# A change to a kernel

A Trainium2 kernel in raw Bass. Each change is traced through the code before it is run; then its result is given, and at the end why.

## The inputs

From the reference program:

~~~python
D_MODEL = 1024
BATCH = 1
SEQ = 512
DEPTH = 2
DEC_BATCH = 8
DEC_SEQ = 1
PAST_LEN = 4096
PAGE_SIZE = 128
N_MIXERS = 2
N_ML = (DEPTH + 1) // 2
N_GD = DEPTH // 2
N_MEM = 256
D_FF = 2816
FFN_RES = 0.5
EPS = 1e-6
ML_HEADS = 4
ML_DV = D_MODEL // ML_HEADS
ML_DQK = ML_DV // 2
ML_CHUNK = 64
ML_PROJ = 2 * ML_HEADS * ML_DQK + 2 * D_MODEL + 2 * ML_HEADS
GD_HEADS = 8
GD_DK = 128
GD_DV = D_MODEL // GD_HEADS
GD_CONV = 4
GD_CHUNK = 64
GD_QKV = 2 * GD_HEADS * GD_DK + GD_HEADS * GD_DV
GD_PROJ = GD_QKV + GD_HEADS * GD_DV + 2 * GD_HEADS
XA_HEADS = 4
XA_DH = D_MODEL // XA_HEADS
kernel_name = 'hybrid_mlstm_gdn_macaron_memory_step'
~~~

The reference program's inputs, by name, type and shape:

~~~text
x_prompt: float32 [1, 512, 1024]
x_sample: float32 [8, 1, 1024]
mem_prompt: float32 [1, 256, 1024]
cache_mem_k: float32 [2, 8, 256, 4, 256]
cache_mem_v: float32 [2, 8, 256, 4, 256]
state_mlstm_C: float32 [1, 8, 4, 128, 256]
state_mlstm_n: float32 [1, 8, 4, 128]
state_mlstm_m: float32 [1, 8, 4]
state_gdn_S: float32 [1, 8, 8, 128, 128]
state_gdn_conv: float32 [1, 8, 3, 3072]
g_ffn1: float32 [2, 1024]
ffn1_w_gate: float32 [2, 1024, 2816]
ffn1_w_up: float32 [2, 1024, 2816]
ffn1_w_down: float32 [2, 2816, 1024]
g_mix: float32 [2, 1024]
ml_w_in: float32 [1, 1024, 3080]
ml_b_i: float32 [1, 4]
ml_b_f: float32 [1, 4]
ml_g_head: float32 [1, 1024]
ml_w_out: float32 [1, 1024, 1024]
gd_w_in: float32 [1, 1024, 4112]
gd_conv_w: float32 [1, 4, 3072]
gd_a_log: float32 [1, 8]
gd_dt_bias: float32 [1, 8]
gd_g_out: float32 [1, 128]
gd_w_out: float32 [1, 1024, 1024]
g_xattn: float32 [2, 1024]
g_mem: float32 [2, 1024]
xa_w_q: float32 [2, 1024, 1024]
xa_w_k: float32 [2, 1024, 1024]
xa_w_v: float32 [2, 1024, 1024]
xa_w_o: float32 [2, 1024, 1024]
g_ffn2: float32 [2, 1024]
ffn2_w_gate: float32 [2, 1024, 2816]
ffn2_w_up: float32 [2, 1024, 2816]
ffn2_w_down: float32 [2, 2816, 1024]
g_final: float32 [1024]
~~~

## The kernel

This version passes the check below. Parts that the changes do not touch are left out, as marked.

~~~python
from contextlib import ExitStack, contextmanager
import concourse.bass as bass
from concourse import mybir
ALU = mybir.AluOpType
ACT = mybir.ActivationFunctionType
AX = mybir.AxisListType
F32 = mybir.dt.float32
F32R = mybir.dt.float32r
BF16 = mybir.dt.bfloat16
P = 128
D = 1024
KC = D // P
LP = 512
NS = 8
T = LP + NS
TH = T // 2
FF = 2816
FC = FF // P
FH = FC // 2
NTG = 5
TG = T // NTG
NMEM = 256
MT = NMEM // P
XH = 4
# ... lines 25 to 27 left out
GH = 8
EPS = 1e-6
TB = LP // P
# ... lines 31 to 33 left out
        self.eng, self.sem, self.base, self.k, self.i, self.per = eng, sem, 0, 0, None, 0
    def link(self, ins):
        self.k += 1
        ins.then_inc(self.sem, 1)
        n = self.base + self.k
        self.eng.wait_ge(self.sem, n if self.i is None else self.i * self.per + n)
    @contextmanager
    def loop(self, count, per):
        self.base, self.k, self.per = self.base + self.k, 0, per
# ... lines 43 to 46 left out
        self.base, self.k, self.i = self.base + count * per, 0, None
class Steps:
    def __init__(self, sem, names):
        self.sem, self.n, self.at = sem, len(names), {x: k + 1 for k, x in enumerate(names)}
        assert len(self.at) == self.n
        self.told = 0
    def done(self, ins, *name, r=0):
        assert self.told % self.n + 1 == self.at[name], (name, self.told)
        self.told += 1
        ins.then_inc(self.sem, 1)
    def wait(self, eng, *name, r=0):
        eng.wait_ge(self.sem, r * self.n + self.at[name])
def halves(ap):
    return ap.rearrange("p (a b) -> p a b", a=2)
def program(nc, a, o):
    with ExitStack() as ctx:
        def sb(name, shape, dt=F32):
            return ctx.enter_context(nc.sbuf_tensor(name, shape, dt))
        def sem(name):
            return ctx.enter_context(nc.semaphore(name))
        x = sb("x", [P, KC, T])
        base_xg = nc.sbuf_base
        xg_hi = sb("xg_hi", [P, KC, T], F32R)
        xg_lo = sb("xg_lo", [P, KC, T], F32R)
        fg = nc.alloc_sbuf_tensor_at("fg", [P, KC, T], F32, offset=base_xg)
        base_raw = nc.sbuf_base
        raw = sb("raw", [P, 4, FH * P])
        w_hi = sb("w_hi", [P, 2, FH * P], F32R)
        w_lo = sb("w_lo", [P, 2, FH * P], F32R)
        base_R = nc.sbuf_base
        R = sb("R", [P, T])
        ssq = sb("ssq", [P, T])
        base_sq = nc.sbuf_base
        sq = sb("sq", [P, 2, T])
        base_tmp = nc.sbuf_base
        tmp = sb("tmp", [P, 3, T + 4])
# ... lines 83 to 85 left out
        ident = sb("ident", [P, P])
# ... lines 87 to 91 left out
        cols = sb("cols", [P, 97])
        convw = sb("convw", [P, 96])
        msq = sb("msq", [TG, NTG])
        rtok = sb("rtok", [TG, NTG])
# ... lines 96 to 99 left out
        base = nc.sbuf_base
# ... lines 101 to 114 left out
        AT_HID, AT_T = 12288, room - 2 * 4 * 4 * TH * 4
        assert AT_HID + FC * T * 4 <= AT_T
        wS = nc.alloc_sbuf_tensor_at("wS", [P, 4, 4, P], F32, offset=base)
        wq7 = nc.alloc_sbuf_tensor_at("wq7", [P, 2, 4, P], F32R, offset=base + 8192)
        hid = nc.alloc_sbuf_tensor_at("hid", [P, FC, T], F32, offset=base + AT_HID)
        hid_lo = nc.alloc_sbuf_tensor_at("hid_lo", [P, FC, T], F32R, offset=base + AT_HID)
        Bf = nc.alloc_sbuf_tensor_at("Bf", [P, KC, T], F32, offset=base + AT_HID + 4 * T * 4)
# ... lines 122 to 127 stand in the diff
        def hid_high():
            at_t = lambda t, k: base + AT_T + t * 4 * TH * 4 + (k // 2) * 4 * 4 * TH * 4 + (k % 2) * T * 4
            at = ([base + T * 4 * k for k in range(3)] + [at_t(0, k) for k in range(4)] + [at_t(3, k) for k in range(4)]
                  + [base_keep + 400 * 4, base + 6240, base + 6240 + T * 4]
                  + [at_t(1, k) for k in range(4)] + [at_t(2, k) for k in range(4)])
            return [nc.alloc_sbuf_tensor_at(f"hid_hi{n}", [P, T], F32R, offset=p) for n, p in enumerate(at)]
        hid_hi = hid_high()
        ACC = ctx.enter_context(nc.psum_tensor("ACC", [P, 4, 512], F32))
        M = ctx.enter_context(nc.psum_tensor("M", [P, 4, 512], F32))
        w_in = [sem(f"w_in{s}") for s in range(4)]
        w_hi_done = sem("w_hi_done")
        w_split = sem("w_split")
        mm_done = sem("mm_done")
        acc_free = sem("acc_free")
# ... lines 142 to 152 left out
        t_b = sem("t_b")
# ... lines 154 to 157 left out
        xg_hi_done = sem("xg_hi_done")
        xg_ready = sem("xg_ready")
        sq_done = sem("sq_done")
        ssq_added = sem("ssq_added")
        nrm_tok = sem("nrm_tok")
        nrm_ms = sem("nrm_ms")
        nrm_pow = sem("nrm_pow")
        nrm_bc = sem("nrm_bc")
# ... lines 166 to 168 left out
        ins_done = sem("ins_done")
# ... lines 170 to 175 left out
        def gcol(name, c):
            return cols[:, vec_at[name] + c:vec_at[name] + c + 1]
# ... lines 178 to 203 left out
        def ffn(which, l, gain_after):
# ... lines 205 to 214 left out
            dp = phase(f"ffn{which}_{l}_down", "down", 2 * KC, FH, down, gain=gain_after, res=n_res[0], factor=0.5,
                       ff=n_ff[0])
# ... lines 217 to 228 left out
        ML_QK, ML_V, ML_O = [phase(name, "proj", 8, KC, by4(cols_src(a["ml_w_in"][0][:, at * P:(at + 8) * P])),
                                   norm=n_norm[0] if at == 0 else None, n0=at)
# ... lines 231 to 260 left out
        xin_s = put("xin_s", [NS, D])
        vec_in = put("vec_in", [97, P])
        conv_in = put("conv_in", [96, P])
# ... lines 264 to 361 left out
        xs = keep[:, 0:264].rearrange("p (n t) -> p n t", n=24)
# ... lines 363 to 374 left out
        def pe_unit(pe, ph, j, i, extra=None, apart=True):
# ... lines 376 to 381 left out
            first, last = (j % 2 == 0, j % 2 == 1) if ph.per_tile == 2 else (True, True)
# ... lines 383 to 390 left out
            for n, (k, these) in enumerate(order):
                wh = w_hi[:, slot, k * P:(k + 1) * P]
                wl = w_lo[:, slot, k * P:(k + 1) * P]
# ... lines 394 to 407 left out
        def pe_norm_tok(pe, r):
            pe.wait_ge(ssq_added, (KC - 1) * (r + 1))
            for g in range(NTG):
                mm = pe.matmul(M[0:TG, 0, g:g + 1], ssq[:, g * TG:(g + 1) * TG], ones[:, 0:1], start=True, stop=True)
            mm.then_inc(nrm_tok, 1)
# ... lines 413 to 418 left out
        def pe_phase(pe, ph, before={}, mid={}, low={}, second=None):
# ... lines 420 to 456 left out
        def sp_phase(sp, ph, first=True, others=True, after={}):
            def unit(i, j):
                u = ph.u0 + j
                if not (isinstance(i, int) and u + 4 * i < 4):
                    sp.wait_ge(w_split, i * 4 + (u - 3))
                if ph.kind == "down" and isinstance(i, int) and i == 0:
                    Q.sp_room(sp, ph.ff, j)
                sp.dma_start(raw[:, j, 0:ph.kn * P].rearrange("p (k c) -> p k c", c=P), ph.src(i, j)).then_inc(w_in[j], 16)
# ... lines 465 to 477 left out
        def act_split(act, ph, i, j, d):
            u, q = ph.u0 + j + d, ph
            n = q.kn * P
            act.wait_ge(w_in[(j + d) % 4], i * 16 + 16 * (u // 4 + 1))
            if d == 2:
                act.wait_ge(mm_done, i * 4 + (u - 1))
            act.activation(w_hi[:, j % 2, 0:n], raw[:, (j + d) % 4, 0:n], ACT.Copy).then_inc(w_hi_done, 1)
        def dve_split(dve, ph, i, j, d):
            u = ph.u0 + j + d
            n = ph.kn * P
            dve.wait_ge(w_hi_done, i * 4 + (u + 1))
            dve.tensor_tensor(w_lo[:, j % 2, 0:n], raw[:, (j + d) % 4, 0:n], w_hi[:, j % 2, 0:n].bitcast(F32),
                              ALU.subtract).then_inc(w_split, 1)
        def split_next(split, eng, ph, j):
# ... lines 492 to 495 left out
            if split is act_split:
                eng.wait_ge(w_in[j - 2], 16 * (u // 4 + 1))
                eng.wait_ge(mm_done, u - 1)
                eng.activation(w_hi[:, s, 0:n], raw[:, j - 2, 0:n], ACT.Copy).then_inc(w_hi_done, 1)
            else:
                eng.wait_ge(w_hi_done, u + 1)
                eng.tensor_tensor(w_lo[:, s, 0:n], raw[:, j - 2, 0:n], w_hi[:, s, 0:n].bitcast(F32),
                                  ALU.subtract).then_inc(w_split, 1)
        def act_chunk(act, c, res, gain, ready):
            ready()
            to = fg if gain == "g_final" else xg_hi
            act.activation(to[:, c, :], x[:, c, :], ACT.Copy, scale=gcol(gain, c)).then_inc(xg_hi_done, 1)
            if c == 0:
                act.activation(ssq[:], x[:, c, :], ACT.Square).then_inc(sq_done, 1)
            else:
                if c > 2:
                    act.wait_ge(ssq_added, (KC - 1) * res + c - 2)
                elif res > 0:
                    act.wait_ge(ssq_added, (KC - 1) * res)
                act.activation(sq[:, c % 2, :], x[:, c, :], ACT.Square).then_inc(sq_done, 1)
        def dve_chunk(dve, c, res, gain):
            dve.wait_ge(xg_hi_done, KC * res + c + 1)
            dve.scalar_tensor_tensor(xg_lo[:, c, :], x[:, c, :], gcol(gain, c), xg_hi[:, c, :].bitcast(F32),
                                     ALU.mult, ALU.subtract).then_inc(xg_ready, 1)
        def pool_chunks(pool, res):
            for c in range(1, KC):
                pool.wait_ge(sq_done, KC * res + c + 1)
# ... lines 523 to 528 stand in the diff
            dve_mean(dve, r)
            dve_spread(dve, own, r)
        def dve_mean(dve, r):
            dve.wait_ge(nrm_tok, r + 1)
            dve.tensor_scalar(msq[:], M[0:TG, 0, 0:NTG], 1.0 / D, EPS, ALU.mult, ALU.add).then_inc(nrm_ms, 1)
        def dve_spread(dve, own, r):
            dve.wait_ge(nrm_bc, r + 1)
            own.link(dve.tensor_copy(R[:, 0:4 * TG], M[:, 1, 0:4 * TG]))
            own.link(dve.tensor_copy(R[:, 4 * TG:T], M[:, 2, 0:TG]))
        def acc_of(pair):
            return ACC[:, 2 * pair:2 * pair + 2, 0:TH]
        def act_phase(act, ph, after={}, first_write=None, first={}):
            its = ph.units // 4
            assert not after or its == 2
            def step(i, j, last):
# ... lines 544 to 546 left out
                if ph.res is not None and (ph.kind == "out" or j % 2 == 1):
# ... lines 548 to 550 left out
                    act_chunk(act, c, ph.res, ph.gain, lambda: act.wait_ge(acc_free, ph.t0 + c + 1))
# ... lines 552 to 568 left out
        def conv_silu(act, q):
# ... lines 570 to 572 left out
            act.activation(gp[:, CONV[q], 0:LP], sq[:, q % 2, 0:LP], ACT.Silu).then_inc(cv_silu, 1)
            if q < 16:
                if q == 0:
                    act.wait_ge(nrm_tok, GD_K.norm + 1)
                if q >= 2:
                    gd_pe.wait(act, "sq", q - 2)
                act.wait_ge(cv_silu, q + 1)
                gd_act.done(act.activation(sqb(q), gp[:, CONV[q], 0:LP], ACT.Square), "sq", q)
        def dve_phase(dve, own, ph, after={}, first={}):
# ... lines 582 to 612 left out
            def unit_step(i, j, last):
# ... lines 614 to 623 left out
                if ph.res is not None:
# ... lines 625 to 629 left out
                    dve.scalar_tensor_tensor(halves(x[:, c, :]), y, ph.factor, halves(x[:, c, :]),
                                             ALU.mult, ALU.add).then_inc(acc_free, 1)
                    if ph.gain != "g_final":
                        dve_chunk(dve, c, ph.res, ph.gain)
                elif ph.kind == "q":
                    n = 4 * i + j
                    dve.tensor_tensor(halves(tmp[:, 2, 0:T]), acc_of(pair), halves(R[:]), ALU.mult).then_inc(acc_free, 1)
                    dve.wait_ge(acc_free, tau1 + 4 * i)
# ... lines 638 to 644 left out
                elif ph.kind in ("proj", "projz"):
                    to = {"proj": pm, "projz": gp}[ph.kind]
                    n = i * 4 + (ph.n0 + j)
                    dst = to[:, bass.ds(n, 1), :].rearrange("p o (a b) -> p (o a) b", a=2)
                    dve.tensor_tensor(dst, acc_of(pair), halves(R[:]), ALU.mult).then_inc(acc_free, 1)
                elif ph.kind == "memkv":
                    to = kT if ph.n0 == 0 else vT
                    dve.tensor_copy(to[:, 4 * i + j, :], ACC[:, 2 * pair, 0:NMEM]).then_inc(acc_free, 1)
# ... lines 653 to 686 left out
        def dve_loop(own, dve, lo, hi, per):
            own.base, own.k, own.per = own.base + own.k - lo * per, 0, per
# ... lines 689 to 691 left out
                assert own.k == per, (own.k, per)
            own.base, own.k, own.i = own.base + hi * per, 0, None
        def steps(name, names):
# ... lines 695 to 702 stand in the diff
        g_split = sem("g_split")
        g_hi = sem("g_hi")
        g_in = sem("g_in")
# ... lines 706 to 726 left out
        def loads_of_setup():
            f = [(xin_s[:], a["x_sample"][:, 0, :])]
            at = 0
            for name in ("g_ffn1", "g_mix", "g_xattn", "g_mem", "g_ffn2", "g_final", "ml_g_head"):
                n = KC * (1 if name == "g_final" else a[name].shape[0])
                src = a[name].rearrange("(c p) -> c p", p=P) if name == "g_final" else a[name].rearrange("l (c p) -> (l c) p", p=P)
                f.append((vec_in[at:at + n, :], src))
                at += n
            f.append((vec_in[96:97, :], a["gd_g_out"]))
            f.append((conv_in[:], a["gd_conv_w"][0].rearrange("j (c p) -> (j c) p", p=P)))
            for n, v in enumerate(["ml_b_i", "ml_b_f", "gd_a_log", "gd_dt_bias"]):
# ... lines 738 to 749 stand in the diff
                             w[:, c0 + k * n:c0 + (k + 1) * n].rearrange("(k p) c -> p k c", p=P)).then_inc(g_in, 16)
        def x_bank(b):
            return (ACC if b < 2 else M)[:, 2 * (b % 2):2 * (b % 2) + 2, :]
        def pe_setup(pe):
            def block(b):
                pe.wait_ge(x_in[b], 16)
                for c in range(KC):
                    mm = pe.transpose(x_bank(b)[:, c // 4, (c % 4) * P:(c % 4 + 1) * P], xin[:, b, c * P:(c + 1) * P], ident[:])
                su_pe.done(mm, "x", b)
# ... lines 759 to 773 stand in the diff
            return x_bank(b)[:, half, :].rearrange("p (c t) -> p c t", c=4)
        def dve_setup(dve, own):
            def block(b):
                su_pe.wait(dve, "x", b)
                su_dve.done(dve.tensor_copy(x_to(b, 0), x_from(b, 0)), "x", b)
            own.link(dve.memset(tmp[:], 0.0))
# ... lines 780 to 793 stand in the diff
        def act_setup(act):
# ... lines 795 to 810 stand in the diff
        def first_split_dve(dve, u):
            dve.wait_ge(w_hi_done, u + 1)
            dve.tensor_tensor(w_lo[:, u, 0:KC * P], raw[:, u, 0:KC * P], w_hi[:, u, 0:KC * P].bitcast(F32),
                              ALU.subtract).then_inc(w_split, 1)
        def pool_setup(pool, own):
            own.link(pool.memset(masks[:, 2, :], 0.0))
            su_pool.done(pool.affine_select(out=ident[:], in_=masks[:, 2, :], compare_op=ALU.not_equal, fill=1.0, base=0,
# ... lines 818 to 839 left out
        class Quads:
# ... lines 841 to 894 left out
            def sp(self, sp, ph, m0=2, m1=NP):
                f = ph.ff
                for m in range(m0, m1):
                    if m < 4:
                        sp.wait_ge(w_split, ph.u0 + m)
# ... lines 900 to 918 left out
            def product(self, pe, u, name):
# ... lines 920 to 923 left out
                    pe.matmul(out, w[:, 0, k], lo, start=False, stop=False, skip_group_check=True)
                    mm = pe.matmul(out, w[:, 1, k], hi, start=False, stop=k == 3, skip_group_check=True)
# ... lines 926 to 932 stand in the diff
                pe.wait_ge(acc_free, ph.t0 + 4)
                pe.wait_ge(t_ready, 4 * f + 1)
# ... lines 935 to 945 left out
            def pe_pair(self, pe, f, u, i=None):
# ... lines 947 to 967 left out
                snapped(3)
                self.product(pe, u, "7")
# ... lines 970 to 977 stand in the diff
                    for d in range(2):
                        self.pe_pair(pe, f, 4 + d, i)
                for u in (NP - 2, NP - 1):
                    self.pe_pair(pe, f, u)
                pe.wait_ge(q_post, self.post(f, NP - 1, "22"))
                self.product(pe, NP - 1, "4")
            def high(self, act, ph, u, group):
                f = ph.ff
# ... lines 986 to 994 left out
                    act.wait_ge(q_mm, self.made(f, u - 1, "4"))
                elif group != "4" and u >= 3:
# ... lines 997 to 1003 stand in the diff
            def low(self, dve, ph, u, group):
# ... lines 1005 to 1019 stand in the diff
                dve.wait_ge(t_b, KC * f + (4 if t == 0 else KC))
                if t in (1, 3):
                    dve.wait_ge(t_f, 4 * f + t)
                a, b, op = [(b12, b11, ALU.subtract), (b22, Tf[:, 0], ALU.add), (b22, b12, ALU.add),
                            (b21, Tf[:, 1], ALU.subtract)][t]
                dve.tensor_tensor(Tf[:, t], a, b, op).then_inc(t_f, 1)
# ... lines 1026 to 1075 stand in the diff
                self.low(dve, ph, 2, "63")
                self.dve_t_low(dve, f, 3)
            def total(self, dve, f, u, name):
                self.raw_wait(dve, f, u)
                if u > 2:
                    dve.wait_ge(q_split, self.split(f, u - 1, "57" if name == "57" else "63"))
                q = lambda n: self.quarter(u, n)
                if name == "57":
                    dve.tensor_tensor(wS[:, 0:2], q("21").unsqueeze(1).to_broadcast([P, 2, 4, P]), wraw[:, u % 2, 1:3],
                                      ALU.subtract).then_inc(q_sum, 1)
                    return
                dve.wait_ge(q_sum, self.summed(f, u, "57" if name == "6" else "6"))
                a, b = {"6": (q("11"), wS[:, 0]), "3": (q("12"), wS[:, 2])}[name]
                dve.tensor_tensor(wS[:, 2 if name == "6" else 3], a, b, ALU.subtract).then_inc(q_sum, 1)
            def keep_part(self, act, ph, u, n):
# ... lines 1091 to 1093 left out
                if u < 4:
                    act.wait_ge(acc_free, ph.t0 + 4)
                else:
                    act.wait_ge(q_post, self.post(f, u - 2, "22"))
                act.activation(snap[:, u % 2, n - 1], self.bank(u, name), ACT.Copy).then_inc(q_snap, 1)
            def silu(self, act, f, u, t):
# ... lines 1100 to 1103 left out
                act.activation(sq[:, t], sq[:, t], ACT.Silu).then_inc(silu_done, 1)
            def hid_high(self, act, f, n):
# ... lines 1106 to 1114 left out
                act.activation(hid_hi[n][:], hid[:, n], ACT.Copy).then_inc(hid_hi_done, 1)
# ... lines 1116 to 1118 left out
            def down_high(self, act, ph, j):
                dn = ph.next
                act.wait_ge(w_in[j], 16 * (dn.u0 // 4 + 1))
                act.wait_ge(q_mm, self.made(ph.ff, NP - 1, "67"[j]))
                act.activation(w_hi[:, j, 0:FH * P], raw[:, j, 0:FH * P], ACT.Copy).then_inc(w_hi_done, 1)
            def down_low(self, dve, ph, j):
                dn = ph.next
                dve.wait_ge(w_hi_done, dn.u0 + j + 1)
                dve.wait_ge(q_mm, self.made(ph.ff, NP - 1, "34"[j]))
                dve.tensor_tensor(w_lo[:, j, 0:FH * P], raw[:, j, 0:FH * P], w_hi[:, j, 0:FH * P].bitcast(F32),
                                  ALU.subtract).then_inc(w_split, 1)
# ... lines 1130 to 1162 left out
            def c1(self, dve, f, u):
# ... lines 1164 to 1166 left out
                dve.tensor_tensor(halves(self.to(u, 0)), sums, snap[:, u % 2, 0:3:2], ALU.add).then_inc(q_post, 1)
            def c11(self, dve, f, u):
                dve.wait_ge(q_mm, self.made(f, u, "2"))
                dve.wait_ge(q_snap, self.snapped(f, u, 1))
                dve.tensor_tensor(self.to(u, 0)[:, 0:TH], self.bank(u, "2"), snap[:, u % 2, 0], ALU.add).then_inc(q_post, 1)
            def c12(self, dve, f, u):
                dve.wait_ge(q_mm, self.made(f, u, "3"))
                dve.wait_ge(q_snap, self.snapped(f, u, 3))
                dve.tensor_tensor(self.to(u, 0)[:, TH:T], self.bank(u, "3"), snap[:, u % 2, 2], ALU.add).then_inc(q_post, 1)
            def c22(self, dve, f, u):
                dve.wait_ge(q_mm, self.made(f, u, "7"))
                dve.wait_ge(q_snap, self.snapped(f, u, 2))
                dve.tensor_tensor(self.to(u, 1)[:, TH:T], self.bank(u, "7"), snap[:, u % 2, 1], ALU.add).then_inc(q_post, 1)
            def c21(self, dve, f, u):
                dve.wait_ge(q_mm, self.made(f, u, "4"))
                dve.tensor_tensor(self.to(u, 1)[:, 0:TH], self.bank(u, "4"), self.scale(u, 1)[:, 0:TH], ALU.mult).then_inc(q_post, 1)
            def to(self, u, t):
                return hid[:, u - 1 + t] if u % 2 else sq[:, t]
            def scale(self, u, t):
# ... lines 1186 to 1189 left out
            def half2(self, dve, f, u):
                self.scaled_wait(dve, f, u, 1)
                dve.wait_ge(q_post, self.post(f, u, "22"))
                y = self.to(u, 1)[:, TH:T]
                dve.tensor_tensor(y, y, self.scale(u, 1)[:, TH:T], ALU.mult)
            def full1(self, dve, f, u):
                self.scaled_wait(dve, f, u, 0)
# ... lines 1197 to 1205 stand in the diff
                        self.low(dve, ph, u, "63")
                        self.low(dve, ph, u, "57")
                        self.half2(dve, f, u - 1)
                    self.total(dve, f, u + 1, "57")
# ... lines 1210 to 1212 left out
                    self.total(dve, f, u + 1, "6")
# ... lines 1214 to 1242 left out
        Q = Quads()
# ... lines 1244 to 1247 left out
        def pool_cache(pool, l, phs):
            for n in range(2 * NS):
                if n < RING:
                    pool.wait_ge(mm_done, phs[1].u0)
# ... lines 1252 to 1256 left out
                src = a["cache_mem_k" if n < NS else "cache_mem_v"][l, n % NS].rearrange("(m p) h d -> p m (h d)", p=P)
                pool.dma_start(cache[:, s], src).then_inc(c_in[s], 16)
        def cache_wait(eng, l, n):
            eng.wait_ge(c_in[n % RING], 16 * (l * (2 * NS // RING) + n // RING + 1))
        def sp_mem(sp, l, phs):
            if l >= 0:
                sp.wait_ge(mm_done, phs[0].u0)
# ... lines 1264 to 1269 left out
        def act_mem(act, own, l, ready):
            def squares():
                ready()
                act.wait_ge(at_in, 16 * (l + 1))
                for m in range(MT):
                    ins = act.activation(memT[:].rearrange("p c m -> p (c m)")[:, m * D:(m + 1) * D], memN[:, m, :],
                                         ACT.Square, accum_out=macc[:, m:m + 1])
                at_act.done(ins, "msq")
# ... lines 1278 to 1313 left out
        def pe_kv_natural(pe, l, n):
            src = kT if n < 2 else vT
# ... lines 1316 to 1482 left out
        def dve_scores(dve, own, l):
# ... lines 1484 to 1507 left out
            def spaced():
                at_pe.wait(dve, "pT8", r=l)
                own.link(dve.memset(pd[:], 0.0))
                for m in range(MT):
                    src = ACC[:, 3, m * 32:(m + 1) * 32].rearrange("p (b h) -> p h b", h=XH)
# ... lines 1513 to 1582 left out
        class MLstm:
# ... lines 1584 to 1599 left out
            gain = cols[:, vec_at["ml_g_head:0"]:vec_at["ml_g_head:0"] + KC]
# ... lines 1601 to 1609 left out
            def sq(self):
# ... lines 1611 to 1747 left out
            def squares(self, pe, h):
                halved = h < MLH - 1
                if halved:
                    ml_pool.wait(pe, "sa", h)
                else:
                    ml_act.wait(pe, "sq", h)
                for b in range(TB):
                    for e in range(1 if halved else 2):
                        mm = pe.matmul(M[:, 3, 4 + b:5 + b], self.sq()[:, e * TB + b], ones[:, 0:1],
                                       start=e == 0, stop=halved or e == 1)
                ml_pe.done(mm, "nsq", h)
# ... lines 1759 to 1764 left out
            def pe(self, pe):
                self.squares(pe, MLH - 1)
                ml_dve.wait(pe, "cp", MLH - 1)
                for c in range(KC):
                    mm = pe.transpose(M[0:NS, c // 4, (c % 4) * P:(c % 4 + 1) * P], pm[:, 8 + c, LP:T], ident[:])
                ml_pe.done(mm, "v8")
                ml_dve.wait(pe, "n", MLH - 2)
                self.spread(pe, MLH - 1)
                ml_pool.wait(pe, "yl", MLH - 2)
                ml_dve.wait(pe, "y8")
# ... lines 1775 to 1792 left out
            def act_hooks(self, act, own):
# ... lines 1794 to 1844 left out
                def squares(h):
                    ml_pe.wait(act, "num", h)
                    if h > 0:
                        ml_pe.wait(act, "nsq", h - 1)
                    ml_act.done(act.activation(self.sq(), M[:, 0:2, :].rearrange("p e (b t) -> p (e b) t", b=TB), ACT.Square), "sq", h)
# ... lines 1850 to 1865 left out
                first = {2 * h + 1: lambda h=h: squares(h) for h in range(MLH)}
# ... lines 1867 to 1907 left out
            def dve_hooks(self, dve, own):
# ... lines 1909 to 1993 left out
                first = {2 * h: lambda h=h: probs(h) for h in range(MLH)}
# ... lines 1995 to 2024 left out
            def dve(self, dve, own):
                t8 = lambda n: ml_t8[:, n, 0:32].rearrange("p (h b) -> p h b", h=MLH)
                heb = lambda n: ml_t8[:, n, :].rearrange("p (h e b) -> p h e b", h=MLH, e=2)
                cb = lambda n: ml_t8[:, n, :].rearrange("p (c b) -> p c b", b=NS)
                last = MLH - 1
                def gated(h):
                    ml_act.wait(dve, "sig", h)
                    ml_dve.wait(dve, "n", h)
                    z = pm[:, 16 + 2 * h:18 + 2 * h, 0:LP]
                    ml_dve.done(dve.tensor_tensor(z, z, pm[:, 8 + 2 * h:10 + 2 * h, 0:LP], ALU.mult), "y", h)
                self.means(dve, own, last)
                gated(last - 1)
                own.link(dve.tensor_copy(ml_t8[:, 9, :], M[:, 3, 64:128]))
                own.link(dve.tensor_tensor(t8(10), heb(9)[:, :, 0, :], heb(9)[:, :, 1, :], ALU.add))
                ml_dve.done(dve.scalar_tensor_tensor(t8(10), t8(10), 1.0 / 256, t8(5), ALU.mult, ALU.add), "ms8")
                ml_act.wait(dve, "r8")
                own.link(dve.reciprocal(t8(11), t8(11)))
                own.link(dve.tensor_tensor(heb(0), heb(7), t8(11).unsqueeze(2).to_broadcast([P, MLH, 2, NS]), ALU.mult))
                own.link(dve.tensor_tensor(cb(0), cb(0), self.gain.unsqueeze(2).to_broadcast([P, KC, NS]), ALU.mult))
                ml_act.wait(dve, "sig", last)
                own.link(dve.tensor_tensor(cb(0), cb(0), pm[:, 16:24, LP:T], ALU.mult))
                ml_pe.wait(dve, "v8")
                own.link(dve.tensor_copy(ml_y_hi[:, :, LP:T], cb(0)))
                ml_dve.done(dve.tensor_tensor(ml_y_lo[:, :, LP:T], cb(0), ml_y_hi[:, :, LP:T].bitcast(F32), ALU.subtract), "y8")
                self.normed(dve, last)
                gated(last)
                z = pm[:, 16 + 2 * last:18 + 2 * last, 0:LP]
                ml_act.wait(dve, "yh", last)
                c = slice(2 * last, 2 * last + 2)
                ml_dve.done(dve.tensor_tensor(ml_y_lo[:, c, 0:LP], z, ml_y_hi[:, c, 0:LP].bitcast(F32), ALU.subtract), "yl", last)
# ... lines 2055 to 2113 left out
        MLX = MLstm()
# ... lines 2115 to 2170 left out
        class Gdn:
# ... lines 2172 to 2347 left out
            def pe(self, pe):
# ... lines 2349 to 2389 left out
                def xt6(n):
                    def ready(g):
                        gd_act.wait(pe, "Y6", n, g)
                        gd_dve.wait(pe, "XT5", n, g)
# ... lines 2394 to 2396 left out
                def u(c):
                    def ready(g):
                        gd_dve.wait(pe, "XT6", c, g)
                        if c > 0:
                            gd_dve.wait(pe, "r", c, g)
                            gd_dve.wait(pe, "n", c - 1, g)
                    src = uu if c > 0 else vNc
# ... lines 2404 to 2554 left out
            def act(self, act, own):
                def values(n):
# ... lines 2557 to 2562 left out
                    for h in range(GH):
                        if h % 4 == 0:
                            gd_pe.wait(act, "v", n, h // 4)
                        ins = act.activation(vNc[:, h, :], M[:, 2 * (h // 4), (h % 4) * P:(h % 4 + 1) * P], ACT.Copy,
                                             scale=self.lnk[:, n * GH + h:n * GH + h + 1])
# ... lines 2568 to 2791 left out
            def dve(self, dve, own):
                hs = lambda g: slice(4 * g, 4 * g + 4)
                ts = lambda c: slice(c * P, (c + 1) * P)
                gain = cols[:, 96:97]
# ... lines 2796 to 3000 left out
        def act_final(act):
            act.wait_ge(nrm_pow, NRES + 1)
            for b in (1, 3):
                fi_pe.wait(act, "t", b)
                fi_act.done(act.activation(yf[:, b, :].rearrange("p (a c) -> p a c", a=2), fi_bank(b), ACT.Copy,
                                           scale=rfin[:, b:b + 1]), "y", b)
# ... lines 3007 to 3043 left out
        def pe_attention(pe, l, phs):
# ... lines 3045 to 3050 left out
            pe_phase(pe, phs[3], mid={0: lambda: at_dve.wait(pe, "yl", XH - 1, r=l)})
# ... lines 3052 to 3068 left out
        def _(sp):
# ... lines 3070 to 3095 left out
            Q.sp(sp, FF21[0])
# ... lines 3097 to 3099 left out
            GDX.sp_end(sp)
        @block.tensor
# ... lines 3102 to 3110 stand in the diff
            pe_phase(pe, ML_O, mid=g, low=low)
            MLX.pe(pe)
            mid, low = MLX.pe_updates(pe)
# ... lines 3114 to 3122 stand in the diff
            pe_phase(pe, GD_V, mid=v)
            pe_phase(pe, GD_Z, mid=z)
            GDX.pe(pe)
            mid, low = GDX.pe_rows(pe)
# ... lines 3127 to 3135 stand in the diff
            own = Own(act, act_own)
            act_loads(act)
            act_setup(act)
            for ph in FF10:
                if ph.kind == "gateup":
                    Q.act(act, ph, None)
                else:
                    act_phase(act, ph)
            qk, v, g, first = MLX.act_hooks(act, own)
# ... lines 3145 to 3167 left out
            for ph in FF21:
                if ph.kind == "gateup":
                    Q.act(act, ph, phases[phases.index(ph) - 1])
# ... lines 3171 to 3173 left out
        @block.vector
        def _(dve):
            own = Own(dve, dve_own)
# ... lines 3177 to 3183 stand in the diff
            dve_phase(dve, own, ML_QK, after=qk)
            dve_phase(dve, own, ML_V, after=v)
            dve_phase(dve, own, ML_O, after=g, first=first)
# ... lines 3187 to 3205 left out
            for ph in FF21:
                if ph.kind == "gateup":
                    Q.dve(dve, own, ph)
                else:
                    dve_phase(dve, own, ph)
            dve_final(dve, own)
        @block.gpsimd
# ... lines 3213 to 3219 stand in the diff
            pool_mem(pool, 0)
            pool_cache(pool, 0, XA0)
            pool_chunks(pool, 3)
            pool_chunks(pool, 4)
            pool_chunks(pool, 5)
            GDX.pool(pool, own)
            pool_chunks(pool, 6)
# ... lines 3227 to 3258 left out
~~~

## The check

Each version is built for the chip and then run in the instruction-level simulator with its race detector on. The run must end, and the outputs must be finite and agree with the reference within bounds. A version can fail by a data race, a semaphore race, a deadlock, NaN or inf, wrong values, a read of memory that it has not written, or a refusal by the build. The simulator fills memory that was never written with NaN and refuses most reads of bytes that still belong to an earlier tile.

## Change 1, to the kernel above

~~~diff
--- before.py
+++ after.py
@@ -122,6 +122,8 @@
         Tf = nc.alloc_sbuf_tensor_at("Tf", [P, 4, 4, TH], F32, offset=base + AT_HID + 12 * T * 4)
         T_hi = nc.alloc_sbuf_tensor_at("T_hi", [P, 4, 4, TH], F32R, offset=base + AT_T)
         T_lo = nc.alloc_sbuf_tensor_at("T_lo", [P, 4, 4, TH], F32R, offset=base + AT_T + 4 * 4 * TH * 4)
+        w2_hi = nc.alloc_sbuf_tensor_at("w2_hi", [P, KC * P], F32R, offset=base + AT_T + 3 * 4 * TH * 4)
+        w2_lo = nc.alloc_sbuf_tensor_at("w2_lo", [P, KC * P], F32R, offset=base + AT_T + 7 * 4 * TH * 4)
         wraw = nc.alloc_sbuf_tensor_at("wraw", [P, 2, 4, 4, P], F32, offset=base_raw)
         wq = nc.alloc_sbuf_tensor_at("wq", [P, 7, 2, 4, P], F32R, offset=base_raw + 16384)
         snap = nc.alloc_sbuf_tensor_at("snap", [P, 2, 3, TH], F32, offset=base_tmp)
@@ -523,6 +525,8 @@
                 if c > 1:
                     pool.wait_ge(ssq_added, (KC - 1) * res + c - 1)
                 pool.tensor_tensor(ssq[:], ssq[:], sq[:, c % 2, :], ALU.add).then_inc(ssq_added, 1)
+            pool_power(pool, res)
+        def pool_power(pool, res):
             pool.wait_ge(nrm_ms, res + 1)
             pool.tensor_tensor(rtok[:], msq[:], mhalf[0:TG, 0:NTG], ALU.pow).then_inc(nrm_pow, 1)
         def dve_norm(dve, own, r):
@@ -695,8 +699,8 @@
             return Steps(sem(name), [n if isinstance(n, tuple) else (n,) for n in names])
         def zeros40(n):
             return pick[0:40, 0:1].to_broadcast([40, n])
-        su_pe = steps("su_pe", [("x", b) for b in range(TB)] + ["vec"])
-        su_dve = steps("su_dve", [("x", b) for b in range(TB)] + ["vec", "xs"])
+        su_pe = steps("su_pe", [("x", b) for b in range(TB)] + ["vec", "conv"])
+        su_dve = steps("su_dve", [("x", b) for b in range(TB)] + ["xs", "conv"])
         su_act = steps("su_act", [("x", b) for b in range(TB)])
         su_pool = steps("su_pool", ["ident", "gm", "const"])
         x_in = [sem(f"x_in{b}") for b in range(TB)]
@@ -738,12 +742,14 @@
                 f.append((small[0:a[v].shape[1], n:n + 1], a[v].rearrange("o h -> h o")))
             return f
         SETUP = loads_of_setup()
+        NVEC = 9
+        vec_done = sem("vec_done")
         def sp_setup(sp):
             for b in range(TB):
                 sp.dma_start(xin[:, b, :], a["x_prompt"][0, b * P:(b + 1) * P, :]).then_inc(x_in[b], 16)
         def act_loads(act):
-            for dst, src in SETUP:
-                act.dma_start(dst, src).then_inc(ins_done, 16)
+            for n, (dst, src) in enumerate(SETUP):
+                act.dma_start(dst, src).then_inc(vec_done if n < NVEC else ins_done, 16)
         def sp_gate(sp, w, c0, n):
             for k, at in ((0, 0), (1, 32)):
                 sp.dma_start(gm_raw[:, :, at:at + n],
@@ -759,15 +765,17 @@
             su_pool.wait(pe, "ident")
             for b in range(TB):
                 block(b)
-            pe.wait_ge(ins_done, 16 * len(SETUP))
-            su_dve.wait(pe, "x", 2)
-            pe.transpose(M[:, 0, 0:97], vec_in[:], ident[0:97, 0:97])
-            pe.transpose(M[:, 0, 128:224], conv_in[:], ident[0:96, 0:96])
+            pe.wait_ge(vec_done, 16 * NVEC)
+            su_dve.wait(pe, "x", 0)
+            pe.transpose(ACC[:, 0, 0:97], vec_in[:], ident[0:97, 0:97])
             for c in range(KC):
-                mm = pe.transpose(M[:, 0, 256 + c * NS:256 + (c + 1) * NS], xin_s[:, c * P:(c + 1) * P], ident[0:NS, 0:NS])
+                mm = pe.transpose(ACC[:, 0, 256 + c * NS:256 + (c + 1) * NS], xin_s[:, c * P:(c + 1) * P], ident[0:NS, 0:NS])
             su_pe.done(mm, "vec")
-            su_dve.wait(pe, "x", TB - 1)
+            su_dve.wait(pe, "xs")
             su_act.wait(pe, "x", TB - 1)
+        def pe_conv(pe):
+            pe.wait_ge(ins_done, 16 * (len(SETUP) - NVEC))
+            su_pe.done(pe.transpose(M[:, 1, 416:512], conv_in[:], ident[0:96, 0:96]), "conv")
         def x_to(b, half):
             return x[:, 4 * half:4 * half + 4, b * P:(b + 1) * P]
         def x_from(b, half):
@@ -780,14 +788,23 @@
             for b in range(TB):
                 block(b)
             su_pe.wait(dve, "vec")
-            own.link(dve.tensor_copy(cols[:], M[:, 0, 0:97]))
-            su_dve.done(dve.tensor_copy(convw[:], M[:, 0, 128:224]), "vec")
-            su_dve.done(dve.tensor_copy(x[:, :, LP:T], M[:, 0, 256:256 + KC * NS].rearrange("p (c t) -> p c t", t=NS)), "xs")
+            own.link(dve.tensor_copy(cols[:], ACC[:, 0, 0:97]))
+            su_dve.done(dve.tensor_copy(x[:, :, LP:T], ACC[:, 0, 256:256 + KC * NS].rearrange("p (c t) -> p c t", t=NS)), "xs")
+            first_split_dve(dve, 0)
+            def squares(c):
+                dve.wait_ge(sq_done, c + 1)
+                if c > 1:
+                    dve.wait_ge(ssq_added, c - 1)
+                dve.tensor_tensor(ssq[:], ssq[:], sq[:, c % 2, :], ALU.add).then_inc(ssq_added, 1)
             for c in range(KC):
-                if c == 3:
-                    first_split_dve(dve, 0)
                 dve_chunk(dve, c, 0, "g_ffn1:0")
-            first_split_dve(dve, 1)
+                if c == 1:
+                    first_split_dve(dve, 1)
+                if c > 1:
+                    squares(c - 1)
+            su_pe.wait(dve, "conv")
+            su_dve.done(dve.tensor_copy(convw[:], M[:, 1, 416:512]), "conv")
+            squares(KC - 1)
             su_pool.wait(dve, "const")
             dve.tensor_copy(two_r[:], two[:])
             own.link(dve.tensor_copy(ident_r[:], ident[0:40, 0:40]))
@@ -795,16 +812,20 @@
             for b in range(TB):
                 su_pe.wait(act, "x", b)
                 su_act.done(act.activation(x_to(b, 1), x_from(b, 1), ACT.Copy), "x", b)
+            first_split_act(act, 0)
             su_dve.wait(act, "xs")
             su_act.wait(act, "x", TB - 1)
-            for c in range(KC):
-                if c == 3:
-                    first_split_act(act, 0)
-                act.activation(xg_hi[:, c, :], x[:, c, :], ACT.Copy, scale=gcol("g_ffn1:0", c)).then_inc(xg_hi_done, 1)
+            def squares(c):
                 if c > 2:
                     act.wait_ge(ssq_added, c - 2)
                 act.activation(ssq[:] if c == 0 else sq[:, c % 2, :], x[:, c, :], ACT.Square).then_inc(sq_done, 1)
-            first_split_act(act, 1)
+            for c in range(KC):
+                act.activation(xg_hi[:, c, :], x[:, c, :], ACT.Copy, scale=gcol("g_ffn1:0", c)).then_inc(xg_hi_done, 1)
+                if c == 1:
+                    first_split_act(act, 1)
+                if c > 0:
+                    squares(c - 1)
+            squares(KC - 1)
         def first_split_act(act, u):
             act.wait_ge(w_in[u], 16)
             act.activation(w_hi[:, u, 0:KC * P], raw[:, u, 0:KC * P], ACT.Copy).then_inc(w_hi_done, 1)
@@ -926,7 +947,7 @@
                 mm.then_inc(q_mm, 1)
             def pe_first(self, pe, ph):
                 f = ph.ff
-                pe.wait_ge(acc_free, ph.t0 + 3)
+                pe.wait_ge(acc_free, ph.t0 + 1)
                 pe.wait_ge(q_split, self.holds(f, 2, "1"))
                 self.product(pe, 2, "1")
                 self.product(pe, 2, "2")
@@ -970,8 +991,9 @@
                 if last:
                     split("2")
                     self.product(pe, u, "2")
-            def pe(self, pe, ph):
+            def pe(self, pe, ph, first=False):
                 f = ph.ff
+                self.pe_plain(pe, ph, first)
                 self.pe_first(pe, ph)
                 self.pe_pair(pe, f, 3)
                 with pe.Fori(1, NP // 2 - 2) as i:
@@ -997,7 +1019,7 @@
                     act.wait_ge(q_mm, max(self.made(f, u - 1, name) for name in group))
                 elif group == "12":
                     act.wait_ge(w_split, ph.u0 + 4)
-                    act.wait_ge(mm_done, ph.u0 + 3)
+                    act.wait_ge(mm_done, ph.u0 + 1)
                 elif group != "4" or u == 3:
                     act.wait_ge(mm_done, ph.u0 + 4)
                 act.activation(self.part(u, group, 0), self.source(u, group), ACT.Copy).then_inc(q_high, 1)
@@ -1005,15 +1027,24 @@
                 dve.wait_ge(q_high, self.split(ph.ff, u, group))
                 dve.tensor_tensor(self.part(u, group, 1), self.source(u, group), self.part(u, group, 0).bitcast(F32),
                                   ALU.subtract).then_inc(q_split, 1)
-            def act_x(self, act, ph, prev):
-                if prev is None:
+            def third_high(self, act, ph, first):
+                if first:
                     su_pool.wait(act, "const")
+                    su_pe.wait(act, "conv")
                 else:
                     act.wait_ge(mm_done, ph.u0)
+                act.wait_ge(w_in[2], 16 * (ph.u0 // 4 + 1))
+                act.activation(w2_hi[:], raw[:, 2, 0:KC * P], ACT.Copy).then_inc(w_hi_done, 1)
+            def third_low(self, dve, ph):
+                dve.wait_ge(w_hi_done, ph.u0 + 3)
+                dve.tensor_tensor(w2_lo[:], raw[:, 2, 0:KC * P], w2_hi[:].bitcast(F32), ALU.subtract).then_inc(w_split, 1)
+            def act_x(self, act, gain):
                 for c in range(KC):
-                    act.activation(Bf[:, c], x[:, c, :], ACT.Copy, scale=gcol(prev.gain if prev else "g_ffn1:0", c)).then_inc(t_b, 1)
-            def act_t(self, act, f, t):
+                    act.activation(Bf[:, c], x[:, c, :], ACT.Copy, scale=gcol(gain, c)).then_inc(t_b, 1)
+            def act_t(self, act, ph, f, t):
                 act.wait_ge(t_f, 4 * f + t + 1)
+                if t == 3:
+                    act.wait_ge(mm_done, ph.u0 + 3)
                 act.activation(T_hi[:, t], Tf[:, t], ACT.Copy).then_inc(t_hi, 1)
             def dve_t(self, dve, f, t):
                 b11, b12, b21, b22 = [Bf[:, 4 * i:4 * i + 4, h * TH:h * TH + TH] for i in range(2) for h in range(2)]
@@ -1026,50 +1057,129 @@
             def dve_t_low(self, dve, f, t):
                 dve.wait_ge(t_hi, 4 * f + t + 1)
                 dve.tensor_tensor(T_lo[:, t], Tf[:, t], T_hi[:, t].bitcast(F32), ALU.subtract).then_inc(t_ready, 1)
+            def plain_bank(self, j):
+                return M[:, 2:4, 0:TH] if j == 2 else acc_of(j % 2)
+            def plain(self, pe, j, k, h):
+                m = slice(h * TH, h * TH + TH)
+                kk = slice(k * P, k * P + P)
+                wh, wl = (w2_hi[:, kk], w2_lo[:, kk]) if j == 2 else (w_hi[:, j % 2, kk], w_lo[:, j % 2, kk])
+                out = self.plain_bank(j)[:, h]
+                pe.matmul(out, wh, xg_hi[:, k, m], start=k == 0, stop=False)
+                pe.matmul(out, wh, xg_lo[:, k, m], start=False, stop=False)
+                return pe.matmul(out, wl, xg_hi[:, k, m], start=False, stop=k == KC - 1)
+            def pe_plain(self, pe, ph, first):
+                f, r, u0, t0 = ph.ff, ph.norm, ph.u0, ph.t0
+                def both(j, k):
+                    for h in range(2):
+                        mm = self.plain(pe, j, k, h)
+                    if k == KC - 1:
+                        mm.then_inc(mm_done, 1)
+                def ready(k):
+                    pe.wait_ge(xg_ready, KC * r + k + 1)
+                pe.wait_ge(w_split, u0 + 1)
+                if first:
+                    for k in range(2):
+                        ready(k)
+                        both(0, k)
+                    pe.wait_ge(w_split, u0 + 2)
+                    for k in range(2):
+                        both(1, k)
+                    for k in range(2, KC):
+                        if k == 4:
+                            pe_conv(pe)
+                        ready(k)
+                        for j in range(2):
+                            both(j, k)
+                else:
+                    pe.wait_ge(acc_free, t0 - 1)
+                    for k in range(KC):
+                        ready(k)
+                        both(0, k)
+                    pe_norm_tok(pe, r)
+                    pe.wait_ge(w_split, u0 + 2)
+                    pe.wait_ge(acc_free, t0)
+                    for h in range(2):
+                        for k in range(KC):
+                            mm = self.plain(pe, 1, k, h)
+                    mm.then_inc(mm_done, 1)
+                for j in (2, 3):
+                    pe.wait_ge(w_split, u0 + j + 1)
+                    if j == 3:
+                        pe.wait_ge(acc_free, t0 + 2)
+                    for h in range(2):
+                        for k in range(KC):
+                            if first and (j, h, k) == (2, 0, 2):
+                                pe_norm_tok(pe, r)
+                            if (j, h, k) == ((2, 1, 2) if first else (2, 0, 1)):
+                                self.pe_spread(pe, r)
+                            mm = self.plain(pe, j, k, h)
+                    mm.then_inc(mm_done, 1)
+            def pe_spread(self, pe, r):
+                pe.wait_ge(nrm_pow, r + 1)
+                for g in range(NTG):
+                    out = M[:, 1, g * TG:(g + 1) * TG] if g < 4 else M[:, 0, P:P + TG]
+                    mm = pe.matmul(out, rtok[:, g:g + 1].to_broadcast([TG, P]), ident[0:TG, 0:TG], start=True, stop=True)
+                mm.then_inc(nrm_bc, 1)
+            def dve_spread(self, dve, own, r):
+                dve.wait_ge(nrm_bc, r + 1)
+                own.link(dve.tensor_copy(R[:, 0:4 * TG], M[:, 1, 0:4 * TG]))
+                own.link(dve.tensor_copy(R[:, 4 * TG:T], M[:, 0, P:P + TG]))
             def act_plain(self, act, ph, prev):
-                f = ph.ff
-                self.act_x(act, ph, prev)
-                act_split(act, ph, 0, 0, 2)
-                self.act_t(act, f, 0)
-                self.act_t(act, f, 1)
-                self.act_t(act, f, 2)
+                f, first = ph.ff, prev is None
+                self.third_high(act, ph, first)
+                self.act_x(act, "g_ffn1:0" if first else prev.gain)
+                for t in range(3):
+                    self.act_t(act, ph, f, t)
+                act_split(act, ph, 0, 1, 2)
                 act.wait_ge(acc_free, ph.t0 + 1)
                 act.activation(tmp[:, 1, 0:T], tmp[:, 0, 0:T], ACT.Silu).then_inc(silu_done, 1)
-                act_split(act, ph, 0, 1, 2)
-                self.act_t(act, f, 3)
                 self.high(act, ph, 2, "12")
                 self.high(act, ph, 2, "4")
+                self.act_t(act, ph, f, 3)
                 act.wait_ge(acc_free, ph.t0 + 3)
                 act.activation(tmp[:, 1, 0:T], tmp[:, 0, 0:T], ACT.Silu).then_inc(silu_done, 1)
                 self.high(act, ph, 2, "57")
                 self.high(act, ph, 2, "63")
-            def dve_plain(self, dve, own, ph):
+            def dve_plain(self, dve, own, ph, first):
                 f, r = ph.ff, ph.norm
                 def gate(n):
                     dve.wait_ge(mm_done, ph.u0 + 2 * n + 1)
-                    dve.tensor_tensor(halves(tmp[:, 0, 0:T]), acc_of(0), halves(R[:]), ALU.mult).then_inc(acc_free, 1)
+                    dve.tensor_tensor(halves(tmp[:, 0, 0:T]), self.plain_bank(2 * n), halves(R[:]), ALU.mult).then_inc(acc_free, 1)
                 def up(n):
                     dve.wait_ge(mm_done, ph.u0 + 2 * n + 2)
                     dve.wait_ge(silu_done, FC * f + n + 1)
                     dve.tensor_tensor(halves(hid[:, n]), acc_of(1), halves(tmp[:, 1, 0:T]), ALU.mult).then_inc(acc_free, 1)
-                self.dve_t(dve, f, 0)
-                self.dve_t(dve, f, 1)
-                dve_mean(dve, r)
-                dve_split(dve, ph, 0, 0, 2)
-                self.dve_t(dve, f, 2)
-                dve_spread(dve, own, r)
+                self.third_low(dve, ph)
+                if first:
+                    dve_mean(dve, r)
+                    self.dve_t(dve, f, 0)
+                    self.dve_t(dve, f, 1)
+                else:
+                    self.dve_t(dve, f, 0)
+                    self.dve_t(dve, f, 1)
+                    dve_mean(dve, r)
+                    self.dve_t(dve, f, 2)
+                    self.dve_t(dve, f, 3)
+                    self.dve_t_low(dve, f, 0)
+                self.dve_spread(dve, own, r)
                 gate(0)
-                self.dve_t(dve, f, 3)
-                self.dve_t_low(dve, f, 0)
-                dve_split(dve, ph, 0, 1, 2)
-                up(0)
-                self.dve_t_low(dve, f, 1)
+                if first:
+                    dve_split(dve, ph, 0, 1, 2)
+                    up(0)
+                    self.dve_t(dve, f, 2)
+                    self.dve_t(dve, f, 3)
+                    self.dve_t_low(dve, f, 0)
+                    self.dve_t_low(dve, f, 1)
+                else:
+                    self.dve_t_low(dve, f, 1)
+                    dve_split(dve, ph, 0, 1, 2)
+                    up(0)
                 self.total(dve, f, 2, "57")
                 gate(1)
                 self.total(dve, f, 2, "6")
                 self.low(dve, ph, 2, "12")
+                self.total(dve, f, 2, "3")
                 self.dve_t_low(dve, f, 2)
-                self.total(dve, f, 2, "3")
                 self.low(dve, ph, 2, "4")
                 up(1)
                 self.low(dve, ph, 2, "57")
@@ -1197,9 +1307,9 @@
                 dve.wait_ge(q_post, self.post(f, u, "11" if u == NP - 1 else "1"))
                 y = self.to(u, 0)
                 dve.tensor_tensor(y, y, self.scale(u, 0), ALU.mult).then_inc(q_hid if u % 2 else q_gate, 1)
-            def dve(self, dve, own, ph):
+            def dve(self, dve, own, ph, first=False):
                 f = ph.ff
-                self.dve_plain(dve, own, ph)
+                self.dve_plain(dve, own, ph, first)
                 for u in range(2, NP - 1):
                     if u > 2:
                         self.c22(dve, f, u - 1)
@@ -3102,9 +3212,10 @@
         def _(pe):
             pe_setup(pe)
             for ph in FF10:
-                pe_phase(pe, ph)
                 if ph.kind == "gateup":
-                    Q.pe(pe, ph)
+                    Q.pe(pe, ph, True)
+                else:
+                    pe_phase(pe, ph)
             qk, v, g, low = MLX.pe_hooks(pe)
             pe_phase(pe, ML_QK, mid=qk)
             pe_phase(pe, ML_V, mid=v)
@@ -3114,9 +3225,10 @@
             pe_phase(pe, ML_OUT, mid=mid, low=low)
             pe_attention(pe, 0, XA0)
             for ph in FF20 + FF11:
-                pe_phase(pe, ph)
                 if ph.kind == "gateup":
                     Q.pe(pe, ph)
+                else:
+                    pe_phase(pe, ph)
             k, q, v, z = GDX.pe_prepare(pe)
             pe_phase(pe, GD_K, mid=k)
             pe_phase(pe, GD_Q, mid=q)
@@ -3127,9 +3239,10 @@
             pe_phase(pe, GD_OUT, mid=mid, low=low, second=lambda: GDX.second_half(pe))
             pe_attention(pe, 1, XA1)
             for ph in FF21:
-                pe_phase(pe, ph)
                 if ph.kind == "gateup":
                     Q.pe(pe, ph)
+                else:
+                    pe_phase(pe, ph)
             pe_final(pe)
         @block.scalar
         def _(act):
@@ -3177,7 +3290,7 @@
             dve_setup(dve, own)
             for ph in FF10:
                 if ph.kind == "gateup":
-                    Q.dve(dve, own, ph)
+                    Q.dve(dve, own, ph, True)
                 else:
                     dve_phase(dve, own, ph)
             qk, v, g, first = MLX.dve_hooks(dve, own)
@@ -3213,7 +3326,7 @@
         def _(pool):
             own = Own(pool, pool_own)
             pool_setup(pool, own)
-            pool_chunks(pool, 0)
+            pool_power(pool, 0)
             pool_chunks(pool, 1)
             MLX.pool(pool, own)
             pool_chunks(pool, 2)
~~~

### Trace

1. The hunks, in order.
- Buffers: w2_hi and w2_lo, 4096 bytes each, at AT_T + 12480 and AT_T + 29120.
- Pool: `pool_power` is split out of `pool_chunks`.
- Setup steps: su_pe gains "conv"; su_dve becomes x, "xs", "conv".
- act_loads: the first 9 loads go to vec_done, the rest to ins_done.
- pe_setup: vec and x_sample transposes move to ACC bank 0. `pe_conv` writes M[:, 1, 416:512].
- dve_setup and act_setup: reordered, with DVE adding the squares for norm 0.
- pe_first: acc_free bound t0+3 becomes t0+1. `Q.pe` calls `pe_plain`.
- high "12": mm_done bound u0+3 becomes u0+1.
- third_high and third_low split unit 2 into w2. `act_t(3)` waits mm_done u0+3.
- plain_bank, plain, pe_plain, pe_spread and dve_spread are new: unit 2 goes to M[:, 2:4], the spread to M banks 1 and 0.
- act_plain and dve_plain: new orders, DVE branching on `first`.
- Call sites: `True` is passed for FF10, and pool runs `pool_power(pool, 0)`.

2. w2 placement. One t of T_hi is 4*260*4 = 4160 bytes, so w2_hi lies in T_hi[:, 3] and w2_lo in T_lo[:, 3]. Could T overwrite w2 while unit 2 still reads it? `if t == 3: act.wait_ge(mm_done, ph.u0 + 3)` holds T_hi[3]. T_lo[3] is written only after t_hi counts 4f+4. Closed.

3. Load counts. xin_s, seven gains and gd_g_out make 9; conv and four small loads make 5. PE waits vec_done 144 and ins_done 80, both full totals. Whether a left-out line also waits on ins_done is not shown.

4. PSUM in setup. ACC bank 0 held half 0 of block 0, which DVE reads; `su_dve.wait(pe, "x", 0)` covers it. The first product into ACC follows the waits for "xs" and for ACT's x 3. `pe_conv` writes columns 416 to 511 of M bank 1, whose ACT reader of block 2 has finished by then. The spread fills 0:416 of that bank, and could collide with DVE's convw read. It waits nrm_pow, which needs nrm_ms from `dve_mean`, issued after the convw copy. DVE is strict FIFO according to the Trainium skill's TensorE page; completion before a later DVE instruction's increment is also needed, and DVE's drain page says the next operation waits for the pipe. Closed for this path.

5. Setup loops. ACT writes xg_hi 0, then xg_hi 1, then w_hi unit 1 (w_hi_done 2), then squares(0), then xg_hi 2 and squares(1). DVE runs chunk 0, chunk 1, split 1, chunk 2, then squares(1) on sq_done 2. In the middle, ACT squares(3) waits ssq_added 1, supplied by DVE at c = 2. Last, ACT squares(7) waits ssq_added 5, which DVE reaches at c = 6. DVE's "conv" wait comes after all eight xg_ready increments, so PE can pass k = 4. DVE squares(7) gives ssq_added 7, the value `pe_norm_tok` needs. No cycle here.

6. pe_first and high "12". wq starts at byte 16384 of raw; w_hi slot 0 starts at 22528. If parts 1 and 2 are wq 0 and 1 (16384 to 24576), they meet raw slot 3 (covered by w_split u0+4) and w_hi slot 0. Slot 0 now serves only unit 0, so mm_done u0+1 fits. Gate 0 frees ACC pair 0 at t0+1, and t0+4 is awaited right after products "1" and "2". The bank map of `bank` is left out, so the exact banks rest on the old t0+3 bound.

7. The first gate/up phase, f = 0, u0 = 0, first = True. Entering it, w_hi_done = 2 and w_split = 2. ACT runs `third_high` after "const" and "conv": w_hi_done = 3. DVE runs `third_low`: w_split = 3. PE begins unit 2, emits nrm_tok at (2, 0, 2), then stops before (2, 1, 2) for nrm_pow.
DVE `dve_mean` gives nrm_ms 1 and pool gives nrm_pow 1. PE spreads, and nrm_bc = 1. Meanwhile ACT's `act_x` fills Bf (t_b 8), and DVE does `dve_t` 0 and 1: t_f = 2.
DVE then spreads R and runs gate(0) on mm_done 1: acc_free = 1.

8. What does DVE run next when first? `dve_split(dve, ph, 0, 1, 2)`: u = 0 + 1 + 2 = 3, so `dve.wait_ge(w_hi_done, i * 4 + (u + 1))` needs w_hi_done 4. The fourth increment is ACT's `act_split(act, ph, 0, 1, 2)`.
Where is ACT? Its order is `for t in range(3): self.act_t(act, ph, f, t)`, then act_split. act_t(0) passes on t_f 1 and act_t(1) on t_f 2. act_t(2) does `act.wait_ge(t_f, 4 * f + t + 1)`, that is t_f 3.
The third t_f increment is `dve_t(dve, f, 2)`. In the first branch it stands after `dve_split` and `up(0)`.
So DVE waits for w_hi_done 4 from ACT, and ACT waits for t_f 3 from DVE.

9. Could another path break the cycle? In the printed code w_hi_done rises only at weight splits on ACT, and ACT is stopped before its next one. t_f rises in `dve_t`, and DVE is stopped before its third. `up(0)` also needs silu_done 1, which ACT issues after the split, so it gives no way round. `act_plain` computes `first` but uses it only for third_high and the gain, never for the order of t = 2. PE finishes unit 2 and then waits w_split 4, a third engine behind the same cycle.

10. The other phases. With first False, DVE runs dve_t 0, 1, mean, 2, 3 before its split. ACT gets t_f 3 and reaches act_split; DVE's `dve_t_low(1)` needs t_hi 2, already given. PE gives nrm_tok before unit 1 and the spread at (2, 0, 1), after unit 2's w_split, so DVE's mean is served. This order holds; only FF10 is affected.

11. Weighing. The printed memory hand-offs examined closed, with the bank map and other ins_done waits unseen. The ACT/DVE cycle in FF10 depends on no timing: each queue is in order and the two waits name increments behind each other. It is met in the first gate/up phase, before any output. The forecast is a deadlock, with DVE on w_hi_done 4 and ACT on t_f 3.

Verdict before the run: it deadlocks (chance of passing: 2 in 100).

### Result

The version deadlocked.

~~~text
DeadlockException: Deadlock detected!
simulate(): machine quiescent with 8 timeline(s) still parked — deadlock:
  Core 0: DVE waits for ACT, ACT waits for DVE.
  The program has branches, so an instruction said to be still to come may never run.
  Core 0: DVE is stuck at I-19233 (TensorTensor, kernel.py:491): w_hi_done (Sem104) is 3 and must be >= 4. ACT I-15369 (Activation, kernel.py:486) would add 1, but comes 2 instructions after I-15366, where ACT is stuck; 212 more instructions would add to it.
  Core 0: ACT is stuck at I-15366 (Activation, kernel.py:1048): t_f (Sem121) is 2 and must be >= 3. DVE I-19238 (TensorTensor, kernel.py:1056) would add 1, but comes 3 instructions after I-19233, where DVE is stuck; 13 more instructions would add to it.
  Core 0: PE is stuck at I-1512 (EventSemaphore, just before kernel.py:1067): w_split (Sem105) is 3 and must be >= 4. DVE I-19233 (TensorTensor, kernel.py:491) would add 1, but DVE is stuck at it; 212 more instructions would add to it.
  Core 0: SP is stuck at I-200 (EventSemaphore, just before kernel.py:926): q_split (Sem113) is 0 and must be >= 2. DVE I-19254 (TensorTensor, kernel.py:1028) would add 1, but comes 12 instructions after I-19233, where DVE is stuck; 323 more instructions would add to it.
  Core 0: PL is stuck at I-24674 (TensorTensor, kernel.py:527): sq_done (Sem127) is 8 and must be >= 10. ACT I-15917 (Activation, kernel.py:511) would add 1, but comes 359 instructions after I-15366, where ACT is stuck; 63 more instructions would add to
~~~

## Trying a fix

Step 8 found it: DVE's `dve_split` wants `w_hi_done` 4 and has 3, while ACT's `act_t` wants `t_f` 3 and has 2. A repair must put `dve_t(dve, f, 2)` before that split; this keeps ACT's shared order, which already suits the other phases.

~~~diff
--- before.py
+++ after.py
@@ -1165,7 +1165,7 @@
                 gate(0)
                 if first:
+                    self.dve_t(dve, f, 2)
                     dve_split(dve, ph, 0, 1, 2)
                     up(0)
-                    self.dve_t(dve, f, 2)
                     self.dve_t(dve, f, 3)
                     self.dve_t_low(dve, f, 0)
~~~

`dve_t` 2 needs only `t_b` 8, which `act_x` has given. ACT then passes `t_f` 3 and splits unit 3, so `w_hi_done` reaches 4. The SiLU follows on `acc_free` 1, and `up(0)` gets it. The number of increments is unchanged. The risk is a second fault hidden so far: the bank map, earlier users of the w2 bytes in later phases, or a left-out wait on `ins_done`. The printed waits otherwise close. Chance of passing: 80 in 100.

The patched version passed the check.

The run confirms the order for FF10 and the unchanged order of the later phases in the simulator; the patched version was not run on a chip. It cures the fault and adds no wait. The split of unit 3 and `up(0)` now stand behind `self.dve_t(dve, f, 2)` on DVE, which gives up part of the new order. "Must" in the sentence on the repair is too strong: for the first call, ACT could instead issue `act_t` for t = 2 after its Silu.

## Why change 1 failed

Each engine takes its instructions in order, so two engines that wait for each other need orders in which every awaited increment can be reached. In the passing kernel, DVE issued `self.dve_t(dve, f, 2)` before its split of unit 3. A chip should hang too, which is inferred: the Trainium skill's page on debugging hangs names unsatisfiable semaphore waits as a cause.

The trace in hindsight. Steps 8 and 9 decided the case and hold: one pairs the two waits, the other closes the ways round.

Step 4 closes the convw read against the spread with the drain. The Trainium skill's VectorE page also says that a next operation that is not held starts earlier, so the drain alone is a weak closing. The deadlocked run did get past the spread, since PE was parked at unit 3's `w_split` wait, and the message shown names no race there.

Step 6 rests on the left-out `bank`, and step 3 leaves other `ins_done` waits open. The patched version passes with those lines unchanged, which settles these doubts for the simulator only. Step 10's order for the later phases is likewise borne out, since the patch leaves that branch alone.

To carry over. When a change reorders waits or increments on one engine, write its in-order sequence beside those of the engines it waits for, once for each branch taken, and check that no wait's increment stands behind a partner's wait that only later instructions of the waiting engine can satisfy.
